# A change to a kernel

A Trainium2 kernel in Tile. Each change is traced through the code before it is run; then its result is given, and at the end why.

## The inputs

From the reference program:

~~~python
D_MODEL = 1024
BATCH = 1
SEQ = 256
DEPTH = 1
CTX_LEN = 256
GRID_W = 64
D_CONV = 1024
CONV_W = 3
N_Q_HEADS = 8
N_KV_HEADS = 2
HEAD_DIM = 128
GROUP = N_Q_HEADS // N_KV_HEADS
ROPE_THETA = 10000.0
D_FF = 2816
Q_BLOCK = 128
EPS = 1e-6
N_MOD = 9
Q_W = N_Q_HEADS * HEAD_DIM
KV_W = N_KV_HEADS * HEAD_DIM
PIECE_WIDTHS = (D_CONV, D_CONV, D_CONV, Q_W, KV_W, KV_W, 2 * D_MODEL)
D_IN = int(sum(PIECE_WIDTHS))
SPLITS = tuple(int(s) for s in np.cumsum(PIECE_WIDTHS)[:-1])
DEPTH_2 = 2
CHUNK = 64
A_HEADS = 4
A_WIDTH = D_MODEL
A_HEAD_DIM = A_WIDTH // A_HEADS
CONV_WIDTH = 4
B_HEADS = 8
B_WIDTH = D_MODEL
B_HEAD_DIM = B_WIDTH // B_HEADS
SB_BLOCK = 128
POOL_WINDOWS = (2, 4, 8, 16)
C_GROUPS = len(POOL_WINDOWS)
C_WIDTH = 2 * D_MODEL
C_GROUP_DIM = C_WIDTH // C_GROUPS
N_EVEN = (DEPTH_2 + 1) // 2
N_ODD = DEPTH_2 // 2
EVEN_SPLITS = [A_WIDTH] * 5 + [A_HEADS] * 2 + [B_WIDTH] * 4
EVEN_IN = sum(EVEN_SPLITS)
EVEN_OUT = A_WIDTH + B_WIDTH
ODD_IN = 2 * C_WIDTH
def setup_inputs(seed=0):
    out = dict(first_inputs(seed))
    for name, value in second_inputs(seed + 1).items():
        if name != "x":
            out[name + "_2"] = value
    return out
def setup_inputs(seed=0):
    import zlib
    import numpy as np
    out = dict(_drawn_inputs(seed))
    spreads = {}
    factors = {'q_norm_g': 8.0,
     'k_norm_g': 8.0,
     'post_norm_g_2': 2.909,
     'bias_i_2': 64.0,
     'head_norm_g_2': 4.2}
    for name, (base, spread) in spreads.items():
        noise = np.random.default_rng([zlib.crc32(name.encode()), seed]).standard_normal(out[name].shape)
        drawn = base * np.exp(spread * noise) if base else spread * noise
        out[name] = __import__('jax').numpy.asarray(drawn.astype(out[name].dtype))
    for name, factor in factors.items():
        out[name] = (out[name] * factor).astype(out[name].dtype)
    return out
~~~

## The kernel

This version passes the check below. Parts that the changes do not touch are left out, as marked.

~~~python
from contextlib import ExitStack
import concourse.bass as bass
import concourse.tile as tile
from concourse import mybir
from concourse._compat import with_exitstack
from concourse.masks import make_identity
F32 = mybir.dt.float32
F32R = mybir.dt.float32r
AF = mybir.ActivationFunctionType
ALU = mybir.AluOpType
AX = mybir.AxisListType
P = 128
D = 1024
KC = D // P
T = 256
DFF = 2816
EPS = 1e-6
SPLIT = 512
@with_exitstack
def block_kernel(ctx: ExitStack, tc: tile.TileContext, a: dict, out: bass.AP):
    nc = tc.nc
    PE, ACT, DVE, POOL = nc.tensor, nc.scalar, nc.vector, nc.gpsimd
    cst = ctx.enter_context(tc.tile_pool(name="cst", bufs=1))
    wp = ctx.enter_context(tc.tile_pool(name="wp", bufs=3))
    bp = ctx.enter_context(tc.tile_pool(name="bp", bufs=42))
    tp = ctx.enter_context(tc.tile_pool(name="tp", bufs=12))
    sp = ctx.enter_context(tc.tile_pool(name="sp", bufs=4))
    pmm = ctx.enter_context(tc.tile_pool(name="pmm", bufs=4, space=bass.MemoryType.PSUM))
    pax = ctx.enter_context(tc.tile_pool(name="pax", bufs=4, space=bass.MemoryType.PSUM))
    def issue_behind(i, earlier):
        for e in earlier:
            tc.add_manual_dep(i.ins, e.ins.name,
                              mybir.DependencyInfo(mybir.DependencyClass.NoSync, mybir.DependencyReason.DATA),
                              reason="issue order")
        return i
    def mmt(name):
        return pmm.tile([P, 512], F32, tag="mm", name=name)
    def axt(name):
        return pax.tile([P, 512], F32, tag="ax", name=name)
    def tmp(name, tag=None):
        return tp.tile([P, 512], F32, tag="t", name=name)
    def big(name, dt=F32):
        return bp.tile([P, 512], dt, tag="B", name=name)
    def pair(t):
        return t.rearrange("p (j n) -> p j n", j=2)
    ident = cst.tile([P, P], F32, tag="ident", name="ident")
# ... lines 47 to 51 left out
    mhalf = cst.tile([P, 4], F32, tag="mhalf", name="mhalf")
# ... lines 53 to 56 left out
    POOL.affine_select(mask_le, ones, pattern=[[1, P]], compare_op=ALU.is_ge, fill=0.0, base=0, channel_multiplier=-1)
    POOL.affine_select(mask_lt, ones, pattern=[[1, P]], compare_op=ALU.is_gt, fill=0.0, base=0, channel_multiplier=-1)
    POOL.affine_select(gt_m, ones, pattern=[[-1, P]], compare_op=ALU.is_gt, fill=0.0, base=0, channel_multiplier=1)
# ... lines 60 to 62 left out
    def load_vec_rows(name, parts, eng=POOL):
        rows = sum(n for _, n in parts)
        raw = tmp("vraw_" + name)[:, 0:P]
        o = 0
        offs = []
        for src, n in parts:
# ... lines 69 to 73 left out
        ps = axt("pv_" + name)
# ... lines 75 to 80 left out
    raw0, n0, _ = load_vec_rows("s", [(v8(a["c"]), 8), (a["c_ctx"].rearrange("(k p) -> k p", p=P), 8)], ACT)
    raw1, n1, _ = load_vec_rows("a", [
        (v8(a["b_mod"]), 72), (v8(a["norm1_g"]), 8), (v8(a["norm2_g"]), 8), (v8(a["norm3_g"]), 8),
        (a["final_g"].rearrange("(k p) -> k p", p=P), 8)])
    sc = cst.tile([P, KC, 2], F32, tag="sc", name="sc")
    ps0 = axt("pv_s")
    PE.transpose(ps0[:, :n0], raw0[:n0, :], ident[:n0, :n0])
    ACT.activation(sc.rearrange("p k s -> p s k"), ps0[:, 0:16].rearrange("p (s k) -> p s k", s=2), AF.Silu)
    def wload(src, kn, ncol, name):
        raw = wp.tile([P, 2112], F32, tag="wr", name="wr_" + name)
        rv = raw[:, :kn * ncol].rearrange("p (k n) -> p k n", k=kn)
        i = nc.sync.dma_start(rv, src.rearrange("(k p) n -> p k n", p=P))
# ... lines 93 to 99 stand in the diff
        for k0 in range(0, kn, hk):
            m = min(hk, kn - k0)
            wh = wp.tile([P, 1024], F32R, tag="wh", name=f"wh{k0}_{name}", bufs=5)
            wl = wp.tile([P, 1024], F32R, tag="wl", name=f"wl{k0}_{name}", bufs=5)
            hv, lv = (t[:, :m * ncol].rearrange("p (k n) -> p k n", k=m) for t in (wh, wl))
# ... lines 105 to 119 stand in the diff
        PE.matmul(ps, lhsT=wh, rhs=xl, start=False, stop=False)
        PE.matmul(ps, lhsT=wl, rhs=xh, start=False, stop=stop)
    def fm_block(ps, w, kn, c, xs, first=True, last=True):
        for k in range(kn):
            mm3(ps, (w[k][0][:, c * P:(c + 1) * P], w[k][1][:, c * P:(c + 1) * P]), xs[k],
                first and k == 0, last and k == kn - 1)
    def fm_two(ps, w, kn, xs, c=0, first=True, last=True):
        for k in range(kn):
# ... lines 128 to 131 left out
    def tm_two(ps, w, kn, xs, first=True, last=True):
        for k in range(kn):
            xh, xl = xs[k]
            for t in range(2):
                s = slice(t * P, (t + 1) * P)
                mm3(ps[:, t * T:(t + 1) * T], (xh[:, s], xl[:, s]), w[k], first and k == 0 and t == 0,
                    last and k == kn - 1 and t == 1)
    def wcol(src, c0, n=256):
        return src[0, :, c0:c0 + n]
    mods = cst.tile([P, 2, 9, KC], F32, tag="mods", name="mods")
# ... lines 142 to 149 left out
    late, late_pool = [], []
    def mod01_load(u):
        q, c = u
        src = a["w_mod"][0].rearrange("(k p) n -> p k n", p=P)
        res = []
# ... lines 155 to 161 left out
        ps = axt(f"pm01_{q}{c}")
# ... lines 163 to 169 left out
    def mod01_col(u, row):
        q, c = u
        pt = axt(f"pmT_{q}{c}")
# ... lines 173 to 176 left out
    def mod01_acc(u, rv):
        q, c = u
        acc = big(f"macc01_{q}{c}")
# ... lines 180 to 188 left out
    def mod_sum(acc, nm, dst, bias, s=1):
        pt = axt(f"pmS{nm}")
# ... lines 191 to 194 left out
        src = red.rearrange("p (s c) -> p s c", s=s) if s > 1 else red
        DVE.tensor_tensor(dst, src, bias, ALU.add)
    def to_fm(src, nm):
        res = []
# ... lines 199 to 215 left out
    for s in range(2):
        for t in range(2):
            for hf in range(2):
                sq = tmp(f"sqi{s}{t}{hf}")
# ... lines 220 to 233 left out
    DVE.tensor_tensor(dg1.rearrange("p (t n) -> p t n", t=4), ident[:, None, :].broadcast_to([P, 4, P]),
                      r1c[:, :, None].broadcast_to([P, 4, P]), ALU.mult)
    prb1 = axt("prb1")
    PE.matmul(prb1, lhsT=ones, rhs=dg1, start=True, stop=True)
    r1b = big("r1b")
    ACT.copy(r1b, prb1)
    wa = wsplit(W1I[0, 0:512, 0:256], 4, 256, "f1a0", POOL)
    wb = wsplit(W1I[0, 0:512, DFF:DFF + 256], 4, 256, "f1b0", POOL)
    for u in U0[2:4]:
# ... lines 243 to 258 stand in the diff
                        mod_sum(acc[:, hf * 512:(hf + 1) * 512], f"{chunk}{s}{hf}", mods[:, s, chunk, c4],
                                bmod[:, chunk * KC + 4 * hf:chunk * KC + 4 * hf + 4])
            yield
    def sq_mean(res, nm, scale=None):
        acc = tmp(f"sqa_{nm}", "sqa")
        for q in range(4):
            dst = acc if q == 0 else tmp(f"sq_{nm}{q}", "sq")
            if scale is None:
                ACT.activation(dst, res[q], AF.Square)
            else:
                for j in range(2):
                    ACT.activation(dst[:, j * T:(j + 1) * T], res[q][:, j * T:(j + 1) * T], AF.Square,
                                   scale=scale[:, 2 * q + j:2 * q + j + 1])
# ... lines 272 to 275 left out
        ps = axt(f"psq_{nm}")
# ... lines 277 to 282 left out
        v = sp.tile([P, 2], F32, tag="rv", name=f"rv_{nm}")
# ... lines 284 to 291 left out
        ps = axt(f"prb_{nm}")
# ... lines 293 to 297 left out
        ps = rbc(rc, nm)
# ... lines 299 to 301 left out
    def gained(res, g, nm):
        xs = []
        for q in range(4):
# ... lines 305 to 308 left out
            xs += split_pair(h, nm, q)
        return xs
    def bc2(r):
        return r[:, None, :].broadcast_to([P, 2, T])
    def scale_plus_one(g, s, chunk, nm):
        G = sp.tile([P, KC], F32, tag="G", name=f"G_{nm}", bufs=4)
        DVE.scalar_tensor_tensor(G, mods[:, s, chunk, :], 1.0, g, ALU.add, ALU.mult)
        return G
# ... lines 317 to 324 stand in the diff
        xs = []
        for k in range(KC):
# ... lines 327 to 339 stand in the diff
        N = n * T
        parts = [(0, 6), (6, 6), (12, 6), (18, 4)]
        for f0, fn in parts:
            hs = []
            for g in range(fn // 2):
                c0 = (f0 + 2 * g) * P
                if first and f0 == 0 and g == 0:
# ... lines 347 to 350 left out
                if n == 2:
                    for j in range(2):
                        pa, pb = mmt(f"pa{nm}{c0}{j}"), mmt(f"pb{nm}{c0}{j}")
                        fm_block(pa, wa, KC, j, xs)
                        fm_block(pb, wb, KC, j, xs)
                        hs += [swi(pa, pb, f"{nm}{f0}{g}{j}")]
                else:
                    pa, pb = mmt(f"pa{nm}{c0}"), mmt(f"pb{nm}{c0}")
                    fm_two(pa, wa, KC, xs)
                    fm_two(pb, wb, KC, xs)
# ... lines 361 to 368 stand in the diff
            if n == 2 and f0 + fn == 22:
                ws = [wsplit(w_out[0, f0 * P:(f0 + fn) * P, g * 256:(g + 1) * 256], fn, 256, f"{nm}o{f0}_{g}")
                      for g in range(4)]
                for i, (res, s) in enumerate(streams):
                    for g in range(4):
                        ps = mmt(f"po{nm}{f0}{g}{s}")
                        fm_two(ps, ws[g], fn, [(H[:, i * T:(i + 1) * T], L[:, i * T:(i + 1) * T]) for H, L in hs])
# ... lines 376 to 382 left out
            for g in range(4):
                w = wsplit(w_out[0, f0 * P:(f0 + fn) * P, g * 256:(g + 1) * 256], fn, 256, f"{nm}o{f0}_{g}")
                if n == 2:
                    for j in range(2):
# ... lines 387 to 389 left out
                        for i, (res, s) in enumerate(streams):
                            d = res[g][:, j * T:(j + 1) * T]
                            DVE.scalar_tensor_tensor(d, ps[:, i * T:(i + 1) * T], gates[i][:, k:k + 1], d,
                                                     ALU.mult, ALU.add)
                else:
                    ps = mmt(f"po{nm}{f0}{g}")
                    fm_two(ps, w, fn, hs)
                    res = streams[0][0]
                    for j in range(2):
# ... lines 399 to 405 stand in the diff
        ACT.activation(s, pa, AF.Silu)
        h = tmp(f"sh_{nm}", "sh")
        DVE.tensor_tensor(h, s, pb, ALU.mult)
        H = big(f"hh_{nm}", F32R)
        L = big(f"hl_{nm}", F32R)
        split(H, L, h)
        return H, L
    def gate(s, chunk, f, nm):
        G = sp.tile([P, KC], F32, tag="gate", name=f"gate_{nm}", bufs=3)
# ... lines 415 to 417 left out
    xs = []
    pab = [mmt(f"pab{i}") for i in range(4)]
    for q in range(4):
        if q == 0:
            wa += wsplit(W1I[0, 512:1024, 0:256], 4, 256, "f1a0b", POOL)
            wb += wsplit(W1I[0, 512:1024, DFF:DFF + 256], 4, 256, "f1b0b", POOL)
        for u in U0[2 * q + 4:2 * q + 6]:
            mraw[u] = mod01_load(u)
        for k in range(2 * q, 2 * q + 2):
            G = sp.tile([P, 2], F32, tag="G1", name=f"G1{k}")
            DVE.tensor_scalar(G, mods[:, :, 1, k], 1.0, g1[:, k:k + 1], ALU.add, ALU.mult)
# ... lines 429 to 436 stand in the diff
                mod01_acc(u, mraw[u])
            else:
                mod01_col(u, mod01_mm(u, mraw[u]))
        for k in range(2 * q, 2 * q + 2):
            for i, (w, j) in enumerate(((wa, 0), (wb, 0), (wa, 1), (wb, 1))):
                mm3(pab[i], (w[k][0][:, j * P:(j + 1) * P], w[k][1][:, j * P:(j + 1) * P]), xs[k], k == 0, k == KC - 1)
    first = [swi(pab[0], pab[1], "f1f0"), swi(pab[2], pab[3], "f1f1")]
    raw2, n2, _ = load_vec_rows("b", [
# ... lines 445 to 455 left out
    raw3, n3, _ = load_vec_rows("c", [(v8(a["pool_scale_2"]), 16)])
# ... lines 457 to 470 left out
    for _ in sd:
        pass
    W1 = a["w_in"]
# ... lines 474 to 477 left out
    for nm in ("q", "k"):
# ... lines 479 to 482 left out
        POOL.tensor_tensor(ct, cs_[:, 0], gb[:, None, :].broadcast_to([P, 2, P]), ALU.mult)
# ... lines 484 to 486 left out
        for j in range(2):
            for b in range(2):
                POOL.tensor_tensor(o5[:, j, :, b, :], s5[:, j, :, b, :], g4[:, :, 1 - b, :], ALU.mult)
        rope[nm] = (ct, st, gb)
# ... lines 491 to 499 stand in the diff
        POOL.tensor_tensor(r, s2, mhalf[:, 0:4], ALU.pow)
        n = tmp(f"hn_{nm}", "nt")
        DVE.tensor_tensor(n.rearrange("p (h d) -> p h d", h=4), ps.rearrange("p (h d) -> p h d", h=4),
                          r[:, :, None].broadcast_to([P, 4, P]), ALU.mult)
        ct, st, gb = rope[which]
        for i, t in enumerate(rtok):
            sl = slice(i * nh * P, (i + 1) * nh * P)
            src = n[:, sl].rearrange("p (h d) -> p h d", h=nh)
            d = dst[:, sl].rearrange("p (h d) -> p h d", h=nh)
            if t is None:
                DVE.tensor_tensor(d, src, gb[:, None, :].broadcast_to([P, nh, P]), ALU.mult)
                continue
            u = tmp(f"hu_{nm}{i}", "nh")
            u4 = u[:, :nh * P].rearrange("p (h a b c) -> p h a b c", a=2, b=2, c=32)
            s4 = n[:, sl].rearrange("p (h a b c) -> p h a b c", a=2, b=2, c=32)
            stv = st[:, t].rearrange("p (a b c) -> p a b c", a=2, b=2)
            for b in range(2):
                for aa in range(2):
                    DVE.tensor_tensor(u4[:, :, aa, b, :], s4[:, :, aa, 1 - b, :],
                                      stv[:, aa, b, :][:, None, :].broadcast_to([P, nh, 32]), ALU.mult)
# ... lines 520 to 531 stand in the diff
                PE.transpose(pt[:, h * T + t * P:h * T + (t + 1) * P],
                             qr[:, t * 256 + h * P:t * 256 + (h + 1) * P], ident)
        q = big(f"qT{g}", F32)
# ... lines 535 to 561 stand in the diff
    osp = [None] * 8
    SC = float(P) ** -0.5
# ... lines 564 to 569 stand in the diff
            mx = sp.tile([P, 4], F32, tag="mx", name=f"mx{h}{t}", bufs=4)
            DVE.tensor_reduce(mx[:, 0:1], ps, AX.X, ALU.max)
            DVE.tensor_scalar(mx[:, 1:2], mx[:, 0:1], -SC, None, ALU.mult)
            p = tmp(f"p{h}{t}", "sh")
# ... lines 574 to 583 stand in the diff
        if h % 2 == 0:
            oH = big(f"oH{h}", F32R)
            oL = big(f"oL{h}", F32R)
            osp[h], osp[h + 1] = [(oH[:, j * T:(j + 1) * T], oL[:, j * T:(j + 1) * T]) for j in range(2)]
        split(osp[h][0], osp[h][1], po[:, :T])
    def fm_pair(w_src, c0, xs, nm, kn=KC):
        w = wsplit(wcol(w_src, c0), kn, 256, nm)
# ... lines 591 to 604 stand in the diff
        for j in range(2):
            k = 2 * g + j
            uj, yj = u[:, j * T:(j + 1) * T], y[:, j * T:(j + 1) * T]
# ... lines 608 to 624 stand in the diff
        m = tmp(f"m{g}", "u")
        DVE.tensor_tensor(m, pm, sg, ALU.mult)
        pg2 = fm_pair(W1, 5632 + c0, xsl, f"ga{g}")
        sg2 = tmp(f"sga{g}", "cg")
        ACT.activation(sg2, pg2, AF.Sigmoid)
        pm2 = fm_pair(a["w_branch_attn"], c0, osp, f"ba{g}")
        m2 = tmp(f"m2{g}", "y")
        DVE.tensor_tensor(m2, pm2, sg2, ALU.mult)
        DVE.tensor_tensor(m, m, m2, ALU.add)
        H = big(f"mh{g}", F32R)
        L = big(f"ml{g}", F32R)
# ... lines 636 to 638 left out
        ps = fm_pair(a["w_out"], g * 256, msp, f"wo{g}")
# ... lines 640 to 644 left out
    xs = mod_split(xl_, 0, g3, 6, 7, "n3")
    ffn(streams, xs, a["ffn2_w_in"], a["ffn2_w_out"], [gate(0, 8, 0.5, "f2")], "f2")
    fpg = sp.tile([P, KC], F32, tag="G", name="fpg")
    DVE.tensor_tensor(fpg, gfin, preg[:, 0, :], ALU.mult)
    xs = gained(xl_, fpg, "e")
# ... lines 650 to 652 left out
    t = sp.tile([P, 2], F32, tag="rt", name="m2s")
    DVE.tensor_tensor(t, rc1, rc1, ALU.mult)
    DVE.tensor_tensor(t, t, m2, ALU.mult)
    rt = rcol(t, "fin2")
# ... lines 657 to 664 left out
    def tm_pair(c0, nm, func=AF.Copy):
        w = wsplit(wcol(WE, c0), KC, 256, nm)
        ps = mmt("p" + nm)
# ... lines 668 to 674 stand in the diff
    nw = 264
    raw = wp.tile([P, KC * nw], F32, tag="wr", name="wr_vb0")
    rv = raw.rearrange("p (k n) -> p k n", k=KC)
    nc.sync.dma_start(rv[:, :, 0:256], wcol(WE, 7176).rearrange("(k p) n -> p k n", p=P))
    nc.sync.dma_start(rv[:, :, 256:264], wcol(WE, 5120, 8).rearrange("(k p) n -> p k n", p=P))
    w = []
    for k0 in (0, 4):
        wh = wp.tile([P, 4 * nw], F32R, tag="wh", name=f"wh_vb0{k0}", bufs=5)
        wl = wp.tile([P, 4 * nw], F32R, tag="wl", name=f"wl_vb0{k0}", bufs=5)
# ... lines 684 to 689 stand in the diff
        for t in range(2):
# ... lines 691 to 697 stand in the diff
            d = xl_[q][:, j * T:(j + 1) * T]
            if q == 0 and j == 0:
                r1 = rbc(rc1, "fin")
            DVE.scalar_tensor_tensor(d, d, gfin[:, 2 * q + j:2 * q + j + 1], r1, ALU.mult, ALU.mult)
    def stick_head(h, q_, k_, ob):
        g, j = h // 2, h % 2
        pz = axt(f"pz{h}")
        PE.matmul(pz[:, 0:T], lhsT=k_[:, 0:P], rhs=q_, start=True, stop=True)
        PE.matmul(pz[:, T:T + P], lhsT=k_[:, P:T], rhs=q_[:, P:T], start=True, stop=True)
# ... lines 707 to 733 stand in the diff
        if g:
            vb.append(tm_pair(7176 + g * 256, f"vb{g}"))
        ps = fm_pair(WE, 5128 + g * 256, xs, f"qb{g}")
        q_ = big(f"qbs{g}")
        DVE.scalar_tensor_tensor(pair(q_), pair(ps), SC, bc2(rtb), ALU.mult, ALU.mult)
        ps = fm_pair(WE, 6152 + g * 256, xs, f"kb{g}")
        k_ = big(f"kbs{g}")
        rmul(k_, ps)
        ob = big(f"osb{g}")
# ... lines 743 to 749 stand in the diff
        u = tmp(f"cu{g}")
        rmul(u, ps)
        acc = big(f"qk{g}")
        for j in range(2):
            k = 2 * g + j
            s, d = u[:, j * T:(j + 1) * T], acc[:, j * T:(j + 1) * T]
            ACT.activation(d, s, AF.Copy, scale=cqk[:, 3, k:k + 1])
            for tap in (2, 1, 0):
                sh = 3 - tap
# ... lines 759 to 768 stand in the diff
            PE.transpose(pgt[0:4, i * T + t * P:i * T + (t + 1) * P], gts[:, t, 4 * i:4 * i + 4], ident)
    gif = big("gif")
    gi, gf = gif[0:4, 0:T], gif[0:4, T:2 * T]
    DVE.tensor_scalar(gi, pgt[0:4, 0:T], bif[:, 0:1], None, ALU.add)
    DVE.tensor_scalar(gf, pgt[0:4, T:2 * T], bif[:, 1:2], None, ALU.add)
# ... lines 774 to 781 stand in the diff
    DVE.tensor_tensor_scan(Mrow, aa, zero4, 0.0, ALU.max, ALU.add)
    DVE.tensor_tensor(mt, bb, Mrow, ALU.add)
    ACT.activation(em, mt, AF.Exp, scale=-1.0)
    ps = axt("pgc")
    for i, src in enumerate((aa, em)):
        for t in range(2):
            PE.transpose(ps[:, (2 * i + t) * 4:(2 * i + t + 1) * 4], src[:, t * P:(t + 1) * P], ident[0:4, 0:4])
    gcol = sp.tile([P, 2, 2, 4], F32, tag="gc", name="gc", bufs=1)
    DVE.tensor_copy(gcol, ps[:, 0:16].rearrange("p (i t h) -> p i t h", i=2, t=2))
    wts = []
    for h in range(4):
        pm = axt(f"pM{h}")
        PE.matmul(pm[:, :T], lhsT=sel[:, h, :], rhs=Mrow, start=True, stop=True)
# ... lines 795 to 807 stand in the diff
        split(H, L, y)
        dst.extend((H[:, j * T:(j + 1) * T], L[:, j * T:(j + 1) * T]) for j in range(2))
    def zgate(c0, nm):
# ... lines 811 to 817 stand in the diff
        pss = axt(f"pS{h}")
        kq = [(qk[4 + h][:, d * T:(d + 1) * T], qk[h][:, d * T:(d + 1) * T]) for d in range(2)]
        for d in range(2):
            PE.matmul(pss[:, 0:T], lhsT=kq[d][0][:, 0:P], rhs=kq[d][1], start=(d == 0), stop=(d == 1))
        for d in range(2):
            PE.matmul(pss[:, T:T + P], lhsT=kq[d][0][:, P:T], rhs=kq[d][1][:, P:T], start=(d == 0), stop=(d == 1))
        DVE.scalar_tensor_tensor(wts[h][:, 0:384], pss[:, 0:384], 1.0 / 16, wts[h][:, 0:384], ALU.mult, ALU.mult)
    oas = []
    def mlstm_head(h):
        st = wts[h]
        hh = tmp(f"hh{h}")
        sm = sp.tile([P, 8], F32, tag="sm", name=f"sm{h}", bufs=3)
        for t in range(2):
            pn = axt(f"pn{h}{t}")
            for s in range(t + 1):
                lt = st[:, t * P:(t + 1) * P] if s == 0 else st[:, T:T + P]
                PE.matmul(pn[:, 0:256], lhsT=lt, rhs=va[h][:, s * 256:(s + 1) * 256], start=(s == 0), stop=(s == t))
            for s in range(t + 1):
                lt = st[:, t * P:(t + 1) * P] if s == 0 else st[:, T:T + P]
                PE.matmul(pn[:, 256:384], lhsT=lt, rhs=ones, start=(s == 0), stop=(s == t))
            DVE.tensor_scalar(sm[:, t:t + 1], pn[:, 256:257], -1.0, gcol[:, 1, t, h:h + 1], ALU.mult, ALU.max)
            DVE.tensor_scalar(sm[:, t:t + 1], pn[:, 256:257], sm[:, t:t + 1], None, ALU.max)
            DVE.reciprocal(sm[:, 2 + t:3 + t], sm[:, t:t + 1])
            DVE.scalar_tensor_tensor(hh[:, t * 256:(t + 1) * 256], pn[:, 0:256], sm[:, 2 + t:3 + t],
                                     oas[h][:, t * 256:(t + 1) * 256], ALU.mult, ALU.mult)
            sq = tmp(f"hsq{h}{t}")
# ... lines 844 to 849 stand in the diff
            DVE.tensor_scalar(v, v, sm[:, 6 + t:7 + t], None, ALU.mult)
            for d in range(2):
                PE.transpose(pt[:, d * T + t * P:d * T + (t + 1) * P], v[:, d * P:(d + 1) * P], ident)
        return pt
    def mlstm_out(h, pt, z):
        y = tmp(f"ya{h}")
        for d in range(2):
            DVE.scalar_tensor_tensor(y[:, d * T:(d + 1) * T], pt[:, d * T:(d + 1) * T], hng[:, 2 * h + d:2 * h + d + 1],
                                     z[:, d * T:(d + 1) * T], ALU.mult, ALU.mult)
        silu_mul_split(yas, y, f"a{h}")
# ... lines 860 to 867 stand in the diff
        DVE.tensor_tensor(y, osb[g], z, ALU.mult)
        silu_mul_split(ybs, y, f"b{g}")
    WO = a["w_out_ab_2"]
    pso = [mmt(f"pwo{g}") for g in range(4)]
    for half, ys in ((0, yas), (1, ybs)):
        for g in range(4):
            w = wsplit(WO[0, half * 1024:(half + 1) * 1024, g * 256:(g + 1) * 256], KC, 256, f"wo{half}{g}")
            fm_two(pso[g], w, KC, ys, 0, half == 0, half == 1)
    gp = sp.tile([P, KC], F32, tag="G", name="gp")
    DVE.tensor_tensor(gp, preg[:, 1, :], postg[:, 0, :], ALU.mult)
    As, Bs, ys = [], [], []
    for q in range(4):
        A = big(f"oA{q}")
# ... lines 881 to 884 left out
    acc = tmp("sqa_po")
    for q in range(4):
# ... lines 887 to 891 left out
        for j in range(2):
            sl = slice(j * T, (j + 1) * T)
# ... lines 894 to 898 left out
    xs = []
# ... lines 900 to 912 left out
    for g in range(8):
        win = g // 2
        ps = fm_pair(WC, g * 256, xs, f"pp{g}")
# ... lines 916 to 918 left out
        pv = pair(p)
        for lv in range(win + 1):
            sh = 1 << lv
# ... lines 922 to 932 left out
        H = big(f"plh{g}", F32R)
        L = big(f"pll{g}", F32R)
# ... lines 935 to 937 left out
        ps = fm_pair(WC, 2048 + g * 256, xs, f"zz{g}")
# ... lines 939 to 942 left out
    ym = []
    for g in range(4):
        w = wsplit(a["pool_w_2"][0, g], 4, 512, f"pw{g}")
        for i in range(2):
# ... lines 947 to 953 left out
            H = big(f"ymh{g}{i}", F32R)
            L = big(f"yml{g}{i}", F32R)
            split(H, L, y)
            ym += [(H[:, j * T:(j + 1) * T], L[:, j * T:(j + 1) * T]) for j in range(2)]
    x3 = [[big(f"x3{t}{hf}") for hf in range(2)] for t in range(2)]
    for t in range(2):
        for hf in range(2):
            ps = axt(f"px3{t}{hf}")
            for k in range(4):
                kk = 4 * hf + k
                PE.transpose(ps[:, k * P:(k + 1) * P],
                             xl_[kk // 2][:, (kk % 2) * T + t * P:(kk % 2) * T + (t + 1) * P], ident)
            ACT.copy(x3[t][hf], ps)
    pgb = [big(f"pgb{hf}") for hf in range(2)]
# ... lines 968 to 994 stand in the diff
        'head_norm_g_2', 'w_out_ab_2', 'w_in_c_2', 'pool_w_2', 'pool_scale_2', 'w_out_c_2']
_OUTS = [((1, 256, 1024), 'float32')]
def _tables():
# ... lines 998 to 1021 left out
    data = {n: _np.ascontiguousarray(inputs[n]) for n in _INS}
# ... lines 1023 to 1032 left out
~~~

## The check

Each version is built for the chip and then run in the instruction-level simulator with its race detector on. The run must end, and the outputs must be finite and agree with the reference within bounds. A version can fail by a data race, a semaphore race, a deadlock, NaN or inf, wrong values, a read of memory that it has not written, or a refusal by the build. The simulator fills memory that was never written with NaN and refuses most reads of bytes that still belong to an earlier tile. Tile gives a tile its slot at its first write; tiles of one tag take their slots in the order in which the code first writes them, while other ready work may be reordered; a deadlock over slots is found when the kernel is built.

## Change 1, to the kernel above

~~~diff
--- before.py
+++ after.py
@@ -93,7 +93,7 @@
         if len(late) == 4 * KC:
             issue_behind(i, late[-1:])
         return raw, rv
-    def wsplit(src, kn, ncol, name, eng=DVE):
+    def wsplit(src, kn, ncol, name, eng=DVE, behind=None):
         _, rv = wload(src, kn, ncol, name)
         res = []
         hk = 1024 // ncol
@@ -105,15 +105,17 @@
             st = max(1, SPLIT // ncol)
             for i in range(0, m, st):
                 e = min(m, i + st)
-                ACT.copy(hv[:, i:e], rv[:, k0 + i:k0 + e, :])
+                h = ACT.copy(hv[:, i:e], rv[:, k0 + i:k0 + e, :])
                 j = eng.tensor_tensor(lv[:, i:e], rv[:, k0 + i:k0 + e, :], hv[:, i:e].bitcast(F32), ALU.subtract)
+                if behind:
+                    issue_behind(h, behind[0:1])
+                    issue_behind(j, behind[1:2])
             res += [(hv[:, i, :], lv[:, i, :]) for i in range(m)]
             if eng is POOL:
                 late_pool.append(j)
         return res
     def split(dstH, dstL, src):
-        ACT.copy(dstH, src)
-        DVE.tensor_tensor(dstL, src, dstH.bitcast(F32), ALU.subtract)
+        return ACT.copy(dstH, src), DVE.tensor_tensor(dstL, src, dstH.bitcast(F32), ALU.subtract)
     def mm3(ps, w, x, start, stop):
         (wh, wl), (xh, xl) = w, x
         PE.matmul(ps, lhsT=wh, rhs=xh, start=start, stop=False)
@@ -243,16 +245,15 @@
         mraw[u] = mod01_load(u)
     def mod_gen(chunk, both):
         accs = [tp.tile([P, 1024], F32, tag="b4", name=f"macc{s}_{chunk}", bufs=2) for s in range(2 if both else 1)]
-        for q in range(4):
-            raw, rv = wload(a["w_mod"][0, q * 256:(q + 1) * 256, chunk * D:(chunk + 1) * D], 2, 1024, f"m{chunk}_{q}")
-            for j in range(2):
-                k = 2 * q + j
-                for s, acc in enumerate(accs):
-                    if k == 0:
-                        issue_behind(DVE.tensor_scalar(acc, rv[:, j, :], sc[:, k, s:s + 1], None, ALU.mult), [startup])
-                    else:
-                        DVE.scalar_tensor_tensor(acc, rv[:, j, :], sc[:, k, s:s + 1], acc, ALU.mult, ALU.add)
-            if q == 3:
+        for k in range(KC):
+            w = wp.tile([P, 1024], F32, tag="wm", name=f"wm{chunk}_{k}", bufs=3)
+            issue_behind(nc.sync.dma_start(w, a["w_mod"][0, k * P:(k + 1) * P, chunk * D:(chunk + 1) * D]), late[-1:])
+            for s, acc in enumerate(accs):
+                if k == 0:
+                    issue_behind(DVE.tensor_scalar(acc, w, sc[:, k, s:s + 1], None, ALU.mult), [startup])
+                else:
+                    DVE.scalar_tensor_tensor(acc, w, sc[:, k, s:s + 1], acc, ALU.mult, ALU.add)
+            if k == KC - 1:
                 for s, acc in enumerate(accs):
                     for hf in range(2):
                         c4 = slice(4 * hf, 4 * hf + 4)
@@ -317,8 +318,9 @@
     def mod_block(H, L, x, r, G, S, nm):
         u = tmp(f"mu_{nm}")[:, :T]
         DVE.scalar_tensor_tensor(u, x, G, r, ALU.mult, ALU.mult)
-        ACT.activation(H, u, AF.Identity, bias=S)
-        return DVE.scalar_tensor_tensor(L, u, S, H.bitcast(F32), ALU.add, ALU.subtract)
+        h = ACT.activation(H, u, AF.Identity, bias=S)
+        return h, DVE.scalar_tensor_tensor(L, u, S, H.bitcast(F32), ALU.add, ALU.subtract)
+    tail = []
     def mod_split(res, s, g, sh, scl, nm):
         r = rsq(sq_mean(res, nm), nm)
         G = scale_plus_one(g, s, scl, nm)
@@ -327,13 +329,14 @@
             if k % 2 == 0:
                 H, L = big(f"xh_{nm}{k}", F32R), big(f"xl_{nm}{k}", F32R)
             j = slice((k % 2) * T, (k % 2 + 1) * T)
-            mod_block(H[:, j], L[:, j], res[k // 2][:, j], r, G[:, k:k + 1], mods[:, s, sh, k:k + 1], f"{nm}{k}")
+            tail[:] = mod_block(H[:, j], L[:, j], res[k // 2][:, j], r, G[:, k:k + 1], mods[:, s, sh, k:k + 1],
+                                f"{nm}{k}")
             xs.append((H[:, j], L[:, j]))
         return xs
     def split_pair(h, nm, q):
         H = big(f"xh_{nm}{q}", F32R)
         L = big(f"xl_{nm}{q}", F32R)
-        split(H, L, h)
+        tail[:] = split(H, L, h)
         return [(H[:, j * T:(j + 1) * T], L[:, j * T:(j + 1) * T]) for j in range(2)]
     def ffn(streams, xs, w_in, w_out, gates, nm, side=None, first=None, after=None):
         n = len(streams)
@@ -361,8 +364,7 @@
                     H, L = swi(pa, pb, f"{nm}{f0}{g}")
                     hs += [(H[:, j * T:(j + 1) * T], L[:, j * T:(j + 1) * T]) for j in range(2)]
                 if side:
-                    next(side, None)
-                    if f0 == 0:
+                    for _ in range(5 if f0 == 0 else 6):
                         next(side, None)
             if side and f0 == 0:
                 next(side, None)
@@ -399,7 +401,7 @@
                         d = res[g][:, j * T:(j + 1) * T]
                         DVE.scalar_tensor_tensor(d, ps[:, j * T:(j + 1) * T], gates[0][:, 2 * g + j:2 * g + j + 1], d,
                                                  ALU.mult, ALU.add)
-                if side:
+                for _ in range(0 if side else 0):
                     next(side, None)
     def swi(pa, pb, nm):
         s = tmp(f"sw_{nm}", "sw")
@@ -429,8 +431,8 @@
             H, L = big(f"xh1{k}", F32R), big(f"xl1{k}", F32R)
             for i, (res, s) in enumerate(streams):
                 sl = slice(i * T, (i + 1) * T)
-                startup = mod_block(H[:, sl], L[:, sl], res[k // 2][:, (k % 2) * T:(k % 2 + 1) * T], r1b[:, sl],
-                                    G[:, s:s + 1], mods[:, s, 0, k:k + 1], f"n1{k}{s}")
+                _, startup = mod_block(H[:, sl], L[:, sl], res[k // 2][:, (k % 2) * T:(k % 2 + 1) * T], r1b[:, sl],
+                                       G[:, s:s + 1], mods[:, s, 0, k:k + 1], f"n1{k}{s}")
             xs.append((H, L))
         for u in U0[2 * q + 2:2 * q + 4]:
             if u in on_dve:
@@ -491,9 +493,9 @@
     xsl, xsc = xsp[0], xsp[1]
     def head_norm_rope(ps, which, nh, rtok, nm, dst):
         sq = tmp(f"hsq_{nm}", "sq")
-        ACT.activation(sq, ps, AF.Square)
         ss = sp.tile([P, 4], F32, tag="ss4", name=f"ss_{nm}", bufs=4)
-        DVE.tensor_reduce(ss, sq.rearrange("p (h d) -> p h d", h=4), AX.X, ALU.add)
+        for h in range(4):
+            ACT.activation(sq[:, h * P:(h + 1) * P], ps[:, h * P:(h + 1) * P], AF.Square, accum_out=ss[:, h:h + 1])
         s2 = sp.tile([P, 4], F32, tag="s24", name=f"s2_{nm}", bufs=4)
         DVE.tensor_scalar(s2, ss, 1.0 / 128, EPS, ALU.mult, ALU.add)
         r = sp.tile([P, 4], F32, tag="r4", name=f"r4_{nm}", bufs=4)
@@ -520,12 +522,13 @@
             DVE.tensor_tensor(d, src, ct[:, t][:, None, :].broadcast_to([P, nh, P]), ALU.mult)
             DVE.tensor_tensor(dst[:, sl], dst[:, sl], u[:, :nh * P], ALU.add)
     qT = [None] * 8
-    for g in range(4):
+    def q_tile(g):
         wq = wsplit(wcol(W1, 3072 + g * 256), KC, 256, f"wq{g}")
         ps = mmt(f"pq{g}")
         tm_two(ps, wq, KC, xsl)
         qr = tmp(f"qr{g}", "sw")
         head_norm_rope(ps, "q", 2, [0, 1], f"q{g}", qr)
+        yield
         pt = axt(f"pqT{g}")
         for h in range(2):
             for t in range(2):
@@ -535,27 +538,27 @@
         ACT.copy(q, pt)
         for h in range(2):
             qT[2 * g + h] = q[:, h * T:(h + 1) * T]
-    wk = wsplit(wcol(W1, 4096), KC, 256, "wk")
+        yield
     kT = [big(f"kT{i}") for i in range(2)]
-    krs = []
-    for half in (0, 1):
+    krs = [None, None]
+    vs = []
+    def k_half(half, w):
         ps = mmt(f"pk{half}")
-        tm_two(ps, wk, KC, xsc if half else xsl)
+        tm_two(ps, w, KC, xsc if half else xsl)
         kr = big(f"kr{half}", F32)
-        head_norm_rope(ps, "k", 2, [0, 1] if half == 0 else [None, None], f"k{half}", kr)
-        krs.insert(0, kr)
-    for kv in range(2):
-        ps = axt(f"pkT{kv}")
-        for i in range(2):
-            for j in range(2):
-                PE.transpose(ps[:, (2 * i + j) * P:(2 * i + j + 1) * P],
-                             krs[i][:, (2 * j + kv) * P:(2 * j + kv + 1) * P], ident)
-        ACT.copy(kT[kv], ps)
-    wv = wsplit(wcol(W1, 4352), KC, 256, "wv")
-    vs = []
-    for half in (0, 1):
+        head_norm_rope(ps, "k", 2, [None, None] if half else [0, 1], f"k{half}", kr)
+        krs[1 - half] = kr
+    def k_turn():
+        for kv in range(2):
+            ps = axt(f"pkT{kv}")
+            for i in range(2):
+                for j in range(2):
+                    PE.transpose(ps[:, (2 * i + j) * P:(2 * i + j + 1) * P],
+                                 krs[i][:, (2 * j + kv) * P:(2 * j + kv + 1) * P], ident)
+            ACT.copy(kT[kv], ps)
+    def v_half(half, w):
         ps = mmt(f"pvv{half}")
-        tm_two(ps, wv, KC, xsc if half else xsl)
+        tm_two(ps, w, KC, xsc if half else xsl)
         v = big(f"v{half}", F32)
         ACT.copy(v, ps)
         vs[0:0] = [v[:, 0:256], v[:, 256:512]]
@@ -564,6 +567,7 @@
     def attn_head(h):
         kv = h // 4
         pT = tp.tile([P, 4, T], F32, tag="b4", name=f"pT{h}", bufs=2)
+        ps_ = []
         for t in range(2):
             ps = axt(f"ps{h}{t}")
             PE.matmul(ps, lhsT=qT[h][:, t * P:(t + 1) * P], rhs=kT[kv], start=True, stop=True)
@@ -574,10 +578,14 @@
             ACT.activation(p, ps, AF.Exp, bias=mx[:, 1:2], scale=SC, accum_out=mx[:, 2:3])
             DVE.reciprocal(mx[:, 3:4], mx[:, 2:3])
             DVE.tensor_scalar(p, p, mx[:, 3:4], None, ALU.mult)
+            ps_.append(p)
+        yield
+        for t, p in enumerate(ps_):
             pt = axt(f"ppt{h}{t}")
             for l in range(4):
                 PE.transpose(pt[:, l * P:(l + 1) * P], p[:, l * P:(l + 1) * P], ident)
             DVE.tensor_copy(pT[:, :, t * P:(t + 1) * P], pt.rearrange("p (l t) -> p l t", l=4))
+        yield
         po = axt(f"po{h}")
         for l in range(4):
             PE.matmul(po[:, :T], lhsT=vs[l][:, kv * P:(kv + 1) * P], rhs=pT[:, l, :], start=(l == 0), stop=(l == 3))
@@ -591,14 +599,13 @@
         ps = mmt("p" + nm)
         fm_two(ps, w, kn, xs)
         return ps
-    ysp = []
-    for g in range(4):
-        c0 = g * 256
-        pc = fm_pair(W1, 1024 + c0, xsl, f"cg{g}")
+    def cg_part(g):
+        pc = fm_pair(W1, 1024 + g * 256, xsl, f"cg{g}")
         cgs = tmp(f"cgs{g}", "cg")
         ACT.copy(cgs, pc)
-        attn_head(2 * g)
-        pv = fm_pair(W1, 2048 + c0, xsl, f"vc{g}")
+        return cgs
+    def vc_part(g, cgs):
+        pv = fm_pair(W1, 2048 + g * 256, xsl, f"vc{g}")
         u = tmp(f"u{g}", "u")
         DVE.tensor_tensor(u, pv, cgs, ALU.mult)
         y = tmp(f"y{g}", "y")
@@ -608,17 +615,50 @@
             DVE.tensor_scalar(yj, uj, cw[:, 1, k:k + 1], None, ALU.mult)
             DVE.scalar_tensor_tensor(yj[:, 1:], uj[:, :T - 1], cw[:, 0, k:k + 1], yj[:, 1:], ALU.mult, ALU.add)
             DVE.scalar_tensor_tensor(yj[:, :T - 1], uj[:, 1:], cw[:, 2, k:k + 1], yj[:, :T - 1], ALU.mult, ALU.add)
-        pb = fm_pair(W1, c0, xsl, f"bg{g}")
+        return y
+    def bg_part(g, y):
+        pb = fm_pair(W1, g * 256, xsl, f"bg{g}")
         DVE.tensor_tensor(y, pb, y, ALU.mult)
         H = big(f"yh{g}", F32R)
         L = big(f"yl{g}", F32R)
         split(H, L, y)
-        ysp += [(H[:, j * T:(j + 1) * T], L[:, j * T:(j + 1) * T]) for j in range(2)]
-        attn_head(2 * g + 1)
+        ysp.extend((H[:, j * T:(j + 1) * T], L[:, j * T:(j + 1) * T]) for j in range(2))
+    running = []
+    def step(new=None):
+        if new is not None:
+            running.append(new)
+        for r in list(running):
+            if next(r, 0) == 0:
+                running.remove(r)
+    ysp = []
+    q0 = q_tile(0)
+    next(q0)
+    wk = wsplit(wcol(W1, 4096), KC, 256, "wk")
+    k_half(0, wk)
+    k_half(1, wk)
+    wv = wsplit(wcol(W1, 4352), KC, 256, "wv")
+    v_half(0, wv)
+    v_half(1, wv)
+    next(q0)
+    k_turn()
+    for g in range(4):
+        cgs = cg_part(g)
+        step(attn_head(2 * g))
+        y = vc_part(g, cgs)
+        step()
+        if g < 3:
+            qg = q_tile(g + 1)
+            next(qg)
+        step()
+        bg_part(g, y)
+        step(attn_head(2 * g + 1))
+        if g < 3:
+            next(qg)
     msp = []
     for g in range(4):
         c0 = g * 256
         pg = fm_pair(W1, 4608 + c0, xsl, f"gc{g}")
+        step()
         sg = tmp(f"sgc{g}", "cg")
         ACT.activation(sg, pg, AF.Sigmoid)
         pm = fm_pair(a["w_branch_conv"], c0, ysp, f"bc{g}")
@@ -668,7 +708,9 @@
         tm_two(ps, w, KC, xs)
         o = big("o" + nm)
         for t in range(2):
-            ACT.activation(o[:, t * T:(t + 1) * T], ps[:, t * T:(t + 1) * T], func, scale=rt[:, t:t + 1])
+            i = ACT.activation(o[:, t * T:(t + 1) * T], ps[:, t * T:(t + 1) * T], func, scale=rt[:, t:t + 1])
+            if func != AF.Copy:
+                issue_behind(i, exps)
         return o
     def rmul(o, ps):
         DVE.tensor_tensor(pair(o), pair(ps), bc2(rtb), ALU.mult)
@@ -684,6 +726,7 @@
         split(wh, wl, raw[:, k0 * nw:(k0 + 4) * nw])
         w += [(wh[:, i * nw:(i + 1) * nw], wl[:, i * nw:(i + 1) * nw]) for i in range(4)]
     vb = [big("vb0")]
+    vb0_act = []
     gts = sp.tile([P, 2, 8], F32, tag="gts", name="gts", bufs=1)
     psv = [mmt(f"pvb0{t}") for t in range(2)]
     for k in range(KC):
@@ -691,7 +734,7 @@
             xh, xl = xs[k]
             mm3(psv[t][:, :nw], (xh[:, t * P:(t + 1) * P], xl[:, t * P:(t + 1) * P]), w[k], k == 0, k == KC - 1)
     for t in range(2):
-        ACT.activation(vb[0][:, t * T:(t + 1) * T], psv[t][:, 0:256], AF.Copy, scale=rt[:, t:t + 1])
+        vb0_act.append(ACT.activation(vb[0][:, t * T:(t + 1) * T], psv[t][:, 0:256], AF.Copy, scale=rt[:, t:t + 1]))
         DVE.tensor_scalar(gts[:, t, :], psv[t][:, 256:264], rt[:, t:t + 1], None, ALU.mult)
     for q in range(4):
         for j in range(2):
@@ -707,27 +750,33 @@
         z = pz[:, 0:384]
         az = tmp(f"az{h}")[:, 0:384]
         ACT.activation(az, z, AF.Abs)
-        ACT.activation(az, az, AF.Exp, scale=-1.0)
-        ACT.activation(az, az, AF.Ln, bias=1.0)
+        issue_behind(ACT.activation(az, az, AF.Exp, scale=-1.0), [ln_set])
+        issue_behind(ACT.activation(az, az, AF.Ln, bias=1.0), [ln_set])
         ls = tmp(f"ls{h}")[:, 0:384]
         DVE.scalar_tensor_tensor(ls, z, 0.0, az, ALU.min, ALU.subtract)
         l1 = tmp(f"l1{h}")
         DVE.tensor_tensor(l1[:, 0:384], ls, z, ALU.subtract)
         for c in (0, T):
             DVE.tensor_tensor(l1[:, c:c + P], l1[:, c:c + P], mask_lt, ALU.mult)
+        yield
         pa = axt(f"paf{h}")
         PE.matmul(pa[:, 0:T], lhsT=gt_m, rhs=l1[:, 0:T], start=True, stop=False)
         PE.matmul(pa[:, P:T], lhsT=ones, rhs=l1[:, T:T + P], start=False, stop=True)
         PE.matmul(pa[:, T:T + P], lhsT=gt_m, rhs=l1[:, T:T + P], start=True, stop=True)
         A = tmp(f"A{h}")
         DVE.tensor_tensor(A[:, 0:384], ls, pa[:, 0:384], ALU.add)
-        ACT.activation(A[:, 0:384], A[:, 0:384], AF.Exp)
+        exps.append(issue_behind(ACT.activation(A[:, 0:384], A[:, 0:384], AF.Exp), [ln_set]))
         for c in (0, T):
             DVE.tensor_tensor(A[:, c:c + P], A[:, c:c + P], mask_lt, ALU.mult)
+        yield
         po = axt(f"pob{h}")
         PE.matmul(po[:, 0:T], lhsT=vb[g][:, j * P:(j + 1) * P], rhs=A[:, 0:T], start=True, stop=False)
         PE.matmul(po[:, P:T], lhsT=vb[g][:, 256 + j * P:256 + (j + 1) * P], rhs=A[:, T:T + P], start=False, stop=True)
         ACT.copy(ob, po[:, :T])
+    def stick_step():
+        step(stick_head(*pend.pop(0)) if pend else None)
+    ln_set = issue_behind(ACT.preload_act_table_set("natural_log_exp_and_others"), vb0_act)
+    exps = []
     osb = []
     pend = []
     for g in range(4):
@@ -743,7 +792,7 @@
         osb.append(ob)
         pend += [(2 * g + j, q_[:, j * T:(j + 1) * T], k_[:, j * T:(j + 1) * T], ob[:, j * T:(j + 1) * T]) for j in range(2)]
         if g:
-            stick_head(*pend.pop(0))
+            stick_step()
     qk = []
     for g in range(8):
         ps = fm_pair(WE, g * 256, xs, f"qk{g}")
@@ -759,10 +808,7 @@
                 DVE.scalar_tensor_tensor(d[:, sh:], s[:, :T - sh], cqk[:, tap, k:k + 1], d[:, sh:],
                                          ALU.mult, ALU.add)
         qk.append(acc)
-        if pend:
-            stick_head(*pend.pop(0))
-    while pend:
-        stick_head(*pend.pop(0))
+        stick_step()
     pgt = axt("pgt")
     for i in range(2):
         for t in range(2):
@@ -774,8 +820,8 @@
     ts = [big(f"gr{i}") for i in range(4)]
     ab, ex, lf, bb, aa, mt, em, Mrow = (ts[i // 2][0:4, (i % 2) * T:(i % 2 + 1) * T] for i in range(8))
     ACT.activation(ab, gf, AF.Abs)
-    ACT.activation(ex, ab, AF.Exp, scale=-1.0)
-    ACT.activation(ab, ex, AF.Ln, bias=1.0)
+    issue_behind(ACT.activation(ex, ab, AF.Exp, scale=-1.0), [ln_set])
+    issue_behind(ACT.activation(ab, ex, AF.Ln, bias=1.0), [ln_set])
     DVE.scalar_tensor_tensor(lf, gf, 0.0, ab, ALU.min, ALU.subtract)
     DVE.tensor_tensor_scan(bb, lf, zero4, 0.0, ALU.add, ALU.add)
     DVE.tensor_tensor(aa, gi, bb, ALU.subtract)
@@ -795,13 +841,16 @@
         wt = big(f"wt{h}")
         DVE.tensor_scalar(wt[:, 0:T], pm[:, 0:T], gcol[:, 0, 0, h:h + 1], 0.0, ALU.subtract, ALU.max)
         DVE.tensor_scalar(wt[:, T:T + P], pm[:, P:T], gcol[:, 0, 1, h:h + 1], 0.0, ALU.subtract, ALU.max)
-        ACT.activation(wt[:, 0:384], wt[:, 0:384], AF.Exp, scale=-1.0)
+        exps.append(issue_behind(ACT.activation(wt[:, 0:384], wt[:, 0:384], AF.Exp, scale=-1.0), [ln_set]))
         for c in (0, T):
             DVE.tensor_tensor(wt[:, c:c + P], wt[:, c:c + P], mask_le, ALU.mult)
         wts.append(wt)
-    va = [tm_pair(2048 + g * 256, f"va{g}") for g in range(4)]
+    va = []
+    for g in range(4):
+        va.append(tm_pair(2048 + g * 256, f"va{g}"))
+        stick_step()
     for g in range(8):
-        ACT.activation(qk[g], qk[g], AF.Silu)
+        issue_behind(ACT.activation(qk[g], qk[g], AF.Silu), exps)
     yas, ybs = [], []
     def silu_mul_split(dst, y, nm):
         H, L = big(f"yh{nm}", F32R), big(f"yl{nm}", F32R)
@@ -811,7 +860,7 @@
         ps = fm_pair(WE, c0, xs, nm)
         z = big("s" + nm)
         rmul(z, ps)
-        ACT.activation(z, z, AF.Silu)
+        issue_behind(ACT.activation(z, z, AF.Silu), exps)
         return z
     sts = []
     for h in range(4):
@@ -844,6 +893,8 @@
             ACT.activation(sq[:, 0:256], hh[:, t * 256:(t + 1) * 256], AF.Square, accum_out=sm[:, 4 + t:5 + t])
         DVE.tensor_scalar(sm[:, 4:6], sm[:, 4:6], 1.0 / 256, EPS, ALU.mult, ALU.add)
         POOL.tensor_tensor(sm[:, 6:8], sm[:, 4:6], mhalf[:, 0:2], ALU.pow)
+        return hh, sm
+    def mlstm_turn(h, hh, sm):
         pt = axt(f"phT{h}")
         for t in range(2):
             v = hh[:, t * 256:(t + 1) * 256]
@@ -860,8 +911,9 @@
     for g in range(4):
         oas.append(tm_pair(3072 + g * 256, f"oa{g}", AF.Sigmoid))
     for g in range(4):
+        hh, sm = mlstm_head(g)
         z = zgate(4096 + g * 256, f"za{g}")
-        mlstm_out(g, mlstm_head(g), z)
+        mlstm_out(g, mlstm_turn(g, hh, sm), z)
     for g in range(4):
         z = zgate(8200 + g * 256, f"zb{g}")
         y = tmp(f"yb{g}")
@@ -968,27 +1020,39 @@
     for hf in range(2):
         late_dma(pgb[hf], a["post_norm_g_2"][1:2, hf * 512:(hf + 1) * 512].broadcast_to([P, 512]))
     WOC = a["w_out_c_2"]
-    pso = [mmt(f"pwc{g}") for g in range(4)]
+    pso = [mmt(f"pwc{g}") for g in range(4)] + [axt("pwc4")]
+    pst = [[pso[g][:, t * T:(t + 1) * T] for t in range(2)] for g in range(3)] + [[pso[3][:, :T], pso[4][:, :T]]]
     yt = [[big(f"yt{t}{hf}") for hf in range(2)] for t in range(2)]
     sst = sp.tile([P, 2, 4], F32, tag="sst", name="sst", bufs=1)
+    def part(g, t):
+        c = slice((g % 2) * 256, (g % 2 + 1) * 256)
+        sq = tmp(f"sqt{g}{t}")
+        ACT.activation(sq[:, :T], pst[g][t], AF.Square, accum_out=sst[:, t, g:g + 1])
+        DVE.tensor_tensor(yt[t][g // 2][:, c], pst[g][t], pgb[g // 2][:, c], ALU.mult)
     for half in range(2):
+        xs = ym[8 * half:8 * half + 8]
         for g in range(4):
             w = wsplit(WOC[0, half * 1024:(half + 1) * 1024, g * 256:(g + 1) * 256], KC, 256, f"woc{half}{g}")
-            tm_two(pso[g], w, KC, ym[8 * half:8 * half + 8], half == 0, half == 1)
-            if half == 1:
-                c = slice((g % 2) * 256, (g % 2 + 1) * 256)
-                for t in range(2):
-                    sq = tmp(f"sqt{g}{t}")
-                    ACT.activation(sq[:, :T], pso[g][:, t * T:(t + 1) * T], AF.Square, accum_out=sst[:, t, g:g + 1])
-                    DVE.tensor_tensor(yt[t][g // 2][:, c], pso[g][:, t * T:(t + 1) * T], pgb[g // 2][:, c], ALU.mult)
-    rf = sp.tile([P, 2], F32, tag="rf", name="rf", bufs=1)
-    DVE.tensor_reduce(rf, sst, AX.X, ALU.add)
-    DVE.tensor_scalar(rf, rf, 1.0 / D, EPS, ALU.mult, ALU.add)
-    POOL.tensor_tensor(rf, rf, mhalf[:, 0:2], ALU.pow)
-    for t in range(2):
-        for hf in range(2):
-            DVE.scalar_tensor_tensor(yt[t][hf], yt[t][hf], rf[:, t:t + 1], x3[t][hf], ALU.mult, ALU.add)
-            nc.sync.dma_start(out[0, t * P:(t + 1) * P, hf * 512:(hf + 1) * 512], yt[t][hf])
+            if g < 3:
+                tm_two(pso[g], w, KC, xs, half == 0, half == 1)
+                if half == 1:
+                    part(g, 0)
+                    part(g, 1)
+                continue
+            for t in range(2):
+                for k in range(KC):
+                    mm3(pst[3][t], tuple(v[:, t * P:(t + 1) * P] for v in xs[k]), w[k], half == 0 and k == 0,
+                        half == 1 and k == KC - 1)
+                if half == 0:
+                    continue
+                part(3, t)
+                rf = sp.tile([P, 1], F32, tag="rf", name=f"rf{t}", bufs=2)
+                DVE.tensor_reduce(rf, sst[:, t], AX.X, ALU.add)
+                DVE.tensor_scalar(rf, rf, 1.0 / D, EPS, ALU.mult, ALU.add)
+                POOL.tensor_tensor(rf, rf, mhalf[:, 0:1], ALU.pow)
+                for hf in range(2):
+                    DVE.scalar_tensor_tensor(yt[t][hf], yt[t][hf], rf, x3[t][hf], ALU.mult, ALU.add)
+                    nc.sync.dma_start(out[0, t * P:(t + 1) * P, hf * 512:(hf + 1) * 512], yt[t][hf])
 _INS = ['x', 'c', 'ctx', 'c_ctx', 'w_mod', 'b_mod', 'norm1_g', 'norm2_g', 'norm3_g', 'ffn1_w_in', 'ffn1_w_out', 'w_in',
         'conv_w', 'q_norm_g', 'k_norm_g', 'w_branch_conv', 'w_branch_attn', 'w_out', 'ffn2_w_in', 'ffn2_w_out',
         'final_g', 'pre_norm_g_2', 'post_norm_g_2', 'w_in_ab_2', 'conv_qk_2', 'bias_i_2', 'bias_f_2',
~~~

### Trace

1. Hunks in diff order.
- `wsplit`: optional `behind`. `split`: returns both instructions.
- `mod_gen`: per-row loads into new tag `wm`, [P,1024] F32, bufs=3, in `wp`. It now yields 8 times a chunk, not 4.
- `mod_block`, `mod_split`, `split_pair`: tuples, new list `tail`.
- `ffn`: different numbers of `next(side)`; the last one becomes `range(0 if side else 0)`.
- `_, startup =` unpacking.
- `head_norm_rope`: four `accum_out` squares instead of a reduce.
- q, k, v code turned into functions; `q_tile` and `attn_head` become generators, with tags `t`, `b4`, `B`, `ax`, `mm`.
- cg/vc/bg parts and a `step` scheduler; one `step()` in the `msp` loop.
- `tm_pair`, `stick_head`, gates: issue-order edges for table sets; `stick_head` becomes a generator driven by `stick_step`.
- `mlstm_head` split into head and turn.
- Last projection: fifth PSUM tile `pwc4`, per-t finish, `rf` [P,1].

2. `mod_gen`. Old row was `q*256 + j*128 + p` with k = 2q+j; new row is `k*P + p`, the same row. k=0 writes `acc` by `tensor_scalar`; k=1..7 accumulate; `if k == KC - 1` sums it. `w` is written by its DMA before either read. The arithmetic is unchanged.

3. Is a gate in `ffn` read before its chunk is done? For f0=0 the old count was 2*2+1 = 5 calls (g=0 takes `first` and makes none), reaching past chunk 2's 4 yields. The new count is 2*5+1 = 11, which is one whole chunk of 8 and 3 yields of the next. Parts 2 to 4 give 18, 18 and 12, so 59 in all, against 7*8 = 56 for chunks 2 to 8, with `for _ in sd: pass` behind them. The order inside `sd` is left out, but every count reached is at least the old position. The empty `range(0 if side else 0)` simply does nothing.

4. Does the added space fit? `wm` adds 3*4096 = 12288 bytes. Known: `wr` 25344, `wh`+`wl` 40960, `bp` 86016, `t` 24576, `b4` 8192, `wm` 12288, in all 197376 bytes. The SBUF page of the Trainium skill gives about 208 KiB usable. That leaves about 15,500 for `cst` and `sp`, whose lines are partly left out, so the total cannot be formed; nothing printed shows an overflow.

5. `split` evaluates its tuple left to right, ACT copy then DVE subtract, the old order. `behind` is passed by no printed call. `tail[:]` receives two instructions and is read by no printed line. `startup` still holds the DVE instruction.

6. `head_norm_rope`: each h writes `ss[:, h:h+1]` from a disjoint 128 columns; all four columns are written before `DVE.tensor_scalar(s2, ss, ...)`. ACT reads PSUM, which is legal for it.

7. Are q and k ready before heads? `next(q0)` runs the projection; `k_half` 0 and 1 fill `krs[1]` and `krs[0]`; `next(q0)` sets `qT[0..1]`; `k_turn` writes both `kT`. `vs` gets half 0, then half 1 in front, as before. For g=0..2, `next(qg)` at the end sets `qT[2g+2]` and `qT[2g+3]` before g+1's `step(attn_head(...))`. Closed by that final `next(qg)`.

8. The scheduler by hand. `attn_head` has two yields, so three calls finish it: S1 softmax, S2 transposes into `pT`, S3 `po` and the `split`. `next(r, 0) == 0` is false for a yielded None and true at the end. `step` runs older generators first.
- g=0: `step(A0)` A0 S1; `step()` A0 S2; `step()` A0 S3; `step(A1)` A1 S1.
- g=1: `step(A2)` A1 S2, A2 S1; `step()` A1 S3, A2 S2; `step()` A2 S3; `step(A3)` A3 S1.
- g=3: `step(A6)` A5 S2, A6 S1; `step()` A5 S3, A6 S2; `step()` A6 S3; `step(A7)` A7 S1.
At the end of the loop A7 has run only S1.

9. `b4` has two slots: A1's `pT` is finished by A1 S3 before A2 S2 writes its own, so two never run short. In `t`, live tiles around `q_tile` are `y`, `qr`, a few norm temporaries and a head's two softmax tiles `p`, well under 12. No slot cycle is seen.

10. Is A7 finished before its output is read? In the `msp` loop, g=0: `pg = fm_pair(... gc0)`, then the only `step()`, which gives A7 S2. Next come `pm` over `ysp`, `m`, `pg2`, `sg2`, and `pm2 = fm_pair(a["w_branch_attn"], c0, osp, ...)`. S3 of A7 has not been emitted. It comes at g=1's `step()`.

11. What does `pm2` at g=0 read? `fm_pair` has `kn=KC` = 8, so `xs[k]` runs to `osp[7]`. Could `osp[7]` still be None, giving a Python error? A6 S3 ran `osp[h], osp[h + 1] = [...]` for h=6, so `osp[7]` is columns 256..511 of `oH6` and `oL6`. A6 wrote only columns 0..255 through `split(osp[6][0], ...)`. Columns 256..511 get their only write from A7's `split`, emitted after g=0's matmuls.

12. Can scheduling rescue it? Tile derives dependencies from accesses in traced order; A7's write comes after the read, so it becomes a write-after-read and is held behind the matmul. Lines 625 to 635 are all printed and hold no other `step`; the lines left out of `fm_two` lie in a callee that gets `osp` as it stands, and lines 636 to 638 come after the read. So the matmul at k=7 reads half a `B` tile that has not been written as this tile. The slot is one of 42 in a pool long since cycled, so the bytes belong to an earlier tile, or are NaN filler if the columns were never touched.

13. The rest, briefly. `stick_step` is called 3 + 8 + 4 = 15 times; eight heads start on calls 1 to 8 and the last finishes on call 10, before the Silus and `osb` reads, so `exps` is full. `ln_set` and `exps` are defined before `stick_head` or a Sigmoid `tm_pair` runs them. `mlstm_turn` receives `hh` and `sm` explicitly. `pwc4` gives t=1 its own bank, so each t's start flag clears its own zero region, as the PSUM page of the Trainium skill describes. `rf` [P,1] is reduced from `sst[:, t]` after all four `part(g, t)`.

14. Weighing. The unfinished head 7 is certain on every schedule, since the traced order itself puts the read first. A space refusal at build is only possible and unsupported by printed lines. NaN later would follow from the same read, after the simulator has already refused it. Forecast: the run stops at the `ba0` matmul over `osp[7]`, on bytes not written for that tile.

Verdict before the run: it reads memory that it has not written, or goes out of bounds (chance of passing: 4 in 100).

### Result

The version read memory that it had not written, or went out of bounds.

~~~text
RuntimeError: Attempt to read data for sbuf tensor oH6_5223 (id: 744) accessed memory that's potentially conflicting with
  - xl_n210_3471 (line 43, id: 526)
~~~

## Trying a fix

Steps 10 to 12 found it: the message's `oH6_5223` (id 744) is read in columns that head 7 never wrote, still held by the earlier `xl_n210_3471` (id 526, line 43). A repair must give head 7 its third turn before `pm2` at g=0.

~~~diff
--- before.py
+++ after.py
@@ -665,4 +665,5 @@
         m = tmp(f"m{g}", "u")
         DVE.tensor_tensor(m, pm, sg, ALU.mult)
+        step()
         pg2 = fm_pair(W1, 5632 + c0, xsl, f"ga{g}")
         sg2 = tmp(f"sga{g}", "cg")
~~~

At g=0 the existing `step()` gives head 7 its transposes and the new one its `po` and `split`, so `osp[7]` is written before `pm2`. Afterwards `running` is empty and later calls do nothing until the stick heads. The turn adds one `ax` tile and no `B` or `t` tile; `oH6` already has its slot. The main risk is a later fault that the stopped run hid, in the stick heads or the last projection, where the printed order looks sound. Chance of passing: 88 in 100.

The patched version passed the check.

The run confirms that the half of `oH6`, and of `oL6`, that head 7's `split` had not yet written was the only fault this check met. The patched version was not run on a chip. The patch cures the fault: head 7's third turn now precedes the read of `osp[7]`. It gives up that turn's later place at g=1 and no part of the change. By the code, two `step()` calls between the attention loop and the `msp` loop would serve as well (not run).

## Why change 1 failed

The deciding rule is the code's emission order: Tile tracks dependencies as traced, so a write emitted after a read is held behind it and cannot supply it. A generator's remaining stages exist for Tile only once `next` has emitted them. The original kernel called `attn_head(2 * g + 1)` directly, finishing head 7 before the `msp` loop. A chip would be harmed too: by the code, `ba0` would multiply stale bytes as head 7's output (not run).

The trace in hindsight. Steps 10 to 12 decided it, and they hold.

False: step 3, "every count reached is at least the old position". After part one's four `w_out` groups the old code had made 5+4 = 9 calls, 2.25 chunks of four; the new one has 11, one chunk of eight and 3 yields of the next. The patched version keeps those counts and passes.

Step 3's "7*8 = 56 for chunks 2 to 8" rests on the left-out construction of `sd`, and step 9's "well under 12" was not counted. Also false: step 4's 40960 for `wh`+`wl`. The printed `wh_vb0` and `wl_vb0` tiles are 4*264 = 1056 columns wide and share those tags, so the two take 42240 bytes, the listed sum is 198656, and about 14,200 are left; the step's conclusion does not change.

The message settles step 12's either-or: the bytes belonged to an earlier tile.

To carry over. When a direct call is turned into a generator advanced by shared `step()` calls, count the calls each generator receives before the first reader of its output, especially where that output is half of a tile another generator allocated.
